# A change to a kernel

A Trainium2 kernel in raw Bass. Each change is traced through the code before it is run; then its result is given, and at the end why.

## The inputs

From the reference program:

~~~python
D_MODEL = 1024
BATCH = 1
SEQ = 1024
DEPTH = 2
SSM_HEADS = 16
SSM_HEAD_DIM = 64
SSM_INNER = SSM_HEADS * SSM_HEAD_DIM
SSM_GROUPS = 2
SSM_STATE = 128
SSM_CONV = 5
SSM_CHUNK = 128
SSM_XBC = SSM_INNER + 2 * SSM_GROUPS * SSM_STATE
POOL_WIDTH = D_MODEL
POOL_WINDOWS = (2, 4, 8, 16)
POOL_GROUP = POOL_WIDTH // len(POOL_WINDOWS)
EVEN_IN = SSM_INNER + SSM_XBC + 2 * SSM_HEADS + POOL_WIDTH
EVEN_MIX = SSM_INNER + POOL_WIDTH
ATT_HEADS = 8
ATT_HEAD_DIM = 64
ATT_BLOCK = 128
REL_BUCKETS = 32
REL_MAX_DIST = 128
FF = 2816
FF_CONV = 3
EPS = 1e-6
N_EVEN = (DEPTH + 1) // 2
N_ODD = DEPTH // 2
kernel_name = 'hybrid_ssd_pool_diffattn_encoder'
~~~

The reference program's inputs, by name, type and shape:

~~~text
x: float32 [1, 1024, 1024]
c: float32 [1, 1024]
norm_g: float32 [2, 4, 1024]
w_ada: float32 [2, 1024, 6144]
b_ada: float32 [2, 6144]
e_w_in: float32 [1, 1024, 3616]
e_conv_w: float32 [1, 5, 1536]
e_conv_b: float32 [1, 1536]
e_dt_bias: float32 [1, 2, 16]
e_a_log: float32 [1, 2, 16]
e_d_skip: float32 [1, 16]
e_ssm_norm: float32 [1, 1024]
e_pool_w: float32 [1, 4, 256, 256]
e_pool_scale: float32 [1, 1024]
e_w_out: float32 [1, 2048, 1024]
o_w_qkv: float32 [1, 1024, 3072]
o_lam_q1: float32 [1, 64]
o_lam_k1: float32 [1, 64]
o_lam_q2: float32 [1, 64]
o_lam_k2: float32 [1, 64]
o_subln: float32 [1, 128]
o_w_o: float32 [1, 1024, 1024]
rel_table: float32 [32, 8]
f_w_up: float32 [2, 1024, 5632]
f_conv_w: float32 [2, 3, 2816]
f_conv_b: float32 [2, 2816]
f_w_down: float32 [2, 2816, 1024]
~~~

## The kernel

This version passes the check below. Parts that the changes do not touch are left out, as marked.

~~~python
from contextlib import ExitStack
import numpy as np
import concourse.bass as bass
from concourse import mybir
P = 128
SEQ = 1024
D = 1024
KT = D // P
CH = SEQ // P
HALF = 512
SSM_HEADS, SSM_HEAD_DIM, SSM_GROUPS, SSM_STATE = 16, 64, 2, 128
HPG = SSM_HEADS // SSM_GROUPS
SSM_XBC = 1024 + 2 * SSM_GROUPS * SSM_STATE
POOL_WINDOWS = (2, 4, 8, 16)
ATT_HEADS, ATT_DH = 8, 64
# ... lines 16 to 25 left out
P_BADA, P_C, P_SSMN, P_PSC, P_SUBLN = 0, 96, 104, 112, 120
P_NG, P_CW = 0, 64
P_FCW, P_FCB, P_CB = 0, 66, 110
# ... lines 29 to 33 left out
ADA_PE, ADA_DVE = (0, 1, 2, 4, 6), (3, 5, 7)
ADA_IN_XS = (1, 1, 1, 1, 1, 0, 1, 1, 1, 1, 1, 0)
def build(nc, io, out):
    ctx = ExitStack()
    with ctx:
        base = (nc.sbuf_base + 31) // 32 * 32
        KB = 1024
        def at(name, kb, shape, dt=F32):
            return nc.alloc_sbuf_tensor_at(name, shape, dt, offset=base + int(kb * KB))
# ... lines 43 to 56 left out
        xin = at("x_in", AR, [P, CH, D])
        rows = at("param_rows", AR + 32, [P, 4, P])
        onehot = at("onehot", AR + 34, [32, 2048])
        frow = at("bias_rows", AR + 34, [ATT_HEADS, 2048])
        relt = at("rel_table", AR + 42, [32, ATT_HEADS])
# ... lines 62 to 73 left out
        pool_w = at("pool_w", AR + 33, [P, 8, 256])
        edge = at("pool_edge", AR + 41, [P, 4, 16])
        dt_row = at("dt_rows", AR + 42, [P, SEQ])
        MS = AR + 82
# ... lines 78 to 86 left out
        lamv = at("lam_v", MS + 3.875, [P, 8])
# ... lines 88 to 95 left out
        pG = ctx.enter_context(nc.psum_tensor("psum_gemm", [P, 2, 1024], F32))
        pM = ctx.enter_context(nc.psum_tensor("psum_misc", [P, 2, 1024], F32))
        def scratch(name, shape):
            return nc.dram_tensor(name, shape, F32, kind="Internal").ap()
# ... lines 100 to 112 left out
        s_par, s_xin = sem("params_then_resident_loaded2"), [sem("x_then_resident_loaded0"), sem("x_then_resident_loaded1")]
        s_atl, s_lam, s_f, s_fc, s_fs = (sem("att_tables_then_resident_loaded3"), sem("lambda_steps"), sem("bias_rows_done"),
# ... lines 115 to 118 left out
        s_parT, s_parC = sem("params_transposed"), sem("params_copied")
        s_cs = sem("silu_c_done")
        s_xT, s_xC = sem("x_transposed"), sem("x_copied")
# ... lines 122 to 125 left out
        s_arow, s_arowC = sem("ada_row_done"), sem("ada_row_copied")
        s_sq, s_squ, s_std, s_rs, s_R = sem("squared"), sem("squares_summed"), sem("std_done"), sem("rstd_done"), sem("rstd_rows")
# ... lines 128 to 136 left out
        s_pconst = sem("pool_const_then_ffn_act_saved")
# ... lines 138 to 147 left out
        def load_unit(sp, u0, i, src):
            s, nk = u0 % 2, src.shape[1]
# ... lines 150 to 152 left out
        def split_hi(act, u0, i=0):
# ... lines 154 to 157 left out
            act.activation(w_hi[:, s], w_raw[:, s], ACT.Copy).then_inc(s_hi, 1)
# ... lines 159 to 217 left out
        def rows_pe(pe, e, h=None):
            pe.wait_ge(s_rs, one_b[e] + (h or 0) + 1)
            for c in range(CH) if h is None else half_cols(h):
                last = pe.transpose(pM[:, rows_slot(e), c * P:(c + 1) * P], rs[:, c:c + 1].to_broadcast([P, P]), ident[:])
            last.then_inc(s_R, 1)
        def std_act(act, e, h=None):
            c = slice(0, 8) if h is None else slice(4 * h, 4 * h + 4)
            act.wait_ge(s_squ, one_b[e] + (h or 0) + 1)
            act.activation(std[:, c], pM[:, 1, c], ACT.Sqrt, bias=eps[:, 0:1], scale=1.0 / D).then_inc(s_std, 1)
        def rstd_dve(dve, e, h=None):
            c = slice(0, 8) if h is None else slice(4 * h, 4 * h + 4)
            dve.wait_ge(s_std, one_b[e] + (h or 0) + 1)
# ... lines 230 to 248 left out
        def shift_act(act, e, u):
            act.wait_ge(s_used, u + 2)
            act.activation(cv[:].rearrange("p x b -> p (x b)"), shift_ps(e), ACT.Copy).then_inc(s_cv, 1)
# ... lines 252 to 283 left out
        def residual(who, eng, e, g, a=None, u=None):
# ... lines 285 to 299 left out
            elif who == "act":
                std_act(eng, e)
                if not last:
                    shift_act(eng, e, u)
                    for k in range(KT):
                        eng.wait_ge(s_resV, res_v(e, k))
                        eng.activation(Hf[:, k], X[:, k], ACT.Copy, scale=a(k)).then_inc(s_hf, 1)
# ... lines 307 to 343 left out
        def tail_first_pe(pe, e, u, dst):
            n = e // 2 - 1
            pe.wait_ge(s_wf, 32 * (n + 1))
            for h in range(2):
                c = (LO_H, HI_H)[h]
                pe.wait_ge(s_eva, EVA[e] + TAIL + 2 + 2 * h)
                for k in range(KT):
# ... lines 351 to 356 left out
                    if (h, k) == (0, 2):
                        pe.wait_ge(s_addV, add_v[e + 1])
                        pe.wait_ge(s_std, one_b[e] + 1)
# ... lines 360 to 371 left out
        def x_sums_pe(pe, e, h):
            pe.wait_ge(s_std, one_b[e])
# ... lines 374 to 379 left out
        def tail_act(act, e, u, a):
# ... lines 381 to 385 left out
            def unnormed(k, h):
                c = (LO_H, HI_H)[h]
                act.wait_ge(s_resV, RES[e] + KT * h + k + 1)
                act.activation(Hf[:, k, c], X[:, k, c], ACT.Copy, scale=a(k)).then_inc(s_hf, 1)
# ... lines 390 to 449 left out
                step(k, 0)
            split_lo(dve, u + 1)
            for k in range(KT):
                step(k, 1)
                if k:
                    x_square(k, 0)
                if k >= 3:
                    x_square(k - 2, 1)
            x_square(6, 1)
            x_square(7, 1)
            shift_dve(dve, e)
        def lo_pool(n):
            return 0
        lo_base = [sum(KT - lo_pool(m) for m in range(n)) for n in range(6)]
        def norm(who, eng, e, src, a, b, between=None, after_first=None):
            between = between or (lambda eng: None)
            n = splits[e]
            np = lo_pool(n)
            def lo(k, done):
                eng.wait_ge(s_nh, KT * n + k + 1)
                if b and who == "pool":
                    eng.wait_ge(s_nt, k + 1)
                if b and who == "dve":
                    i = eng.scalar_tensor_tensor(Hl[:, k], O[:, k], b(k), Hh[:, k].bitcast(F32), ALU.add, ALU.subtract)
                else:
                    i = eng.tensor_tensor(Hl[:, k], O[:, k], Hh[:, k].bitcast(F32), ALU.subtract)
                i.then_inc(done, 1)
            if who == "pe":
                if e == 0:
# ... lines 479 to 485 stand in the diff
                std_act(eng, e)
                between(eng)
                for k in range(KT):
                    eng.wait_ge(s_t1, t1_b[e] + k + 1)
                    if e:
                        eng.wait_ge(s_pair, KT * (e // 2 - 1) + k + 1)
                    if b:
                        eng.activation(Hh[:, k], O[:, k], ACT.Identity, bias=b(k)).then_inc(s_nh, 1)
                        if 1 <= k <= np:
                            eng.wait_ge(s_nh, KT * n + k)
                            eng.activation(O[:, k - 1], O[:, k - 1], ACT.Identity, bias=b(k - 1)).then_inc(s_nt, 1)
                    else:
# ... lines 498 to 503 stand in the diff
                for k in scale_dve(eng, e, src, a):
                    if not np and k:
                        lo(k - 1, s_nlV)
                    if k == 1 and after_first:
                        after_first(eng)
                for k in range(np or KT - 1, KT):
                    lo(k, s_nlV)
                eng.wait_ge(s_nlV, lo_base[n + 1])
                if np:
                    eng.wait_ge(s_nlP, np * (n + 1))
            else:
                between(eng)
                for k in range(np):
                    lo(k, s_nlP)
        def normed(pe, e, also=None):
            n = splits[e]
            np = lo_pool(n)
            def wait(k):
                if k < np:
                    pe.wait_ge(s_nlP, np * n + k + 1)
                else:
                    pe.wait_ge(s_nlV, lo_base[n] + k - np + 1)
                if also:
                    also(k)
            return wait
        def a_of(n):
            return lambda k: coef[:, n, k:k + 1]
        def mod_of(layer, which):
            return lambda k: mods[:, layer * 48 + which * 8 + k:layer * 48 + which * 8 + k + 1]
        def ada_owner(b):
            if b < ADA_START:
                return s_adaV, ADA_DVE.index(b) + 1
            return s_adaV, len(ADA_DVE) + b - ADA_START + 1
# ... lines 537 to 564 left out
        def ada_pe(pe, b):
            pe.wait_ge(*ada_owner(b))
            if b >= ADA_END:
                r = b - ADA_END
                pe.matmul(pG[0:NR, 0, 512:768], pick[:, NR - 1 - r:2 * NR - 1 - r], ada_part(b), start=(r == 0),
                          stop=(b == ADA_ALL - 1), skip_group_check=True).then_inc(s_red, 1)
                return
            if b >= ADA_START:
                r = b - ADA_START
                pe.matmul(pM[0:NR, 1, 512:768], pick[:, NR - 1 - r:2 * NR - 1 - r], ada_r[b % 2][:], start=(r == 0),
                          stop=(r == NR - 1), skip_group_check=True).then_inc(s_red, 1)
                return
            for m in range(2):
                last = pe.matmul(pM[:, 1, 512 + 2 * b + m:513 + 2 * b + m], ada_part(b)[:, m * P:(m + 1) * P],
                                 ones[:, 0:1], start=True, stop=True)
            last.then_inc(s_red, 1)
        def ada_load(sp, b):
            if b >= ADA_START + 2:
                sp.wait_ge(*ada_owner(b - 2))
            l, c = divmod(b * 256, 6 * D)
            sp.dma_start(ada_w[:, b % 2], unit_src(io["w_ada"][l], 0, 8, c, 256)).then_inc(s_adaL[b % 2], 16)
        w_in = io["e_w_in"][0]
        w_out = io["e_w_out"][0]
        def pool_tile(j):
            return 2 * (3 - j // 2) + j % 2
        def in_cols(u):
            if u < U_U:
                return 1024 + SSM_XBC + 32 - P
            if u < U_XS:
                return 1024 + SSM_XBC + 32 + pool_tile(u - U_U) * P
            if u < U_Z:
                return 1024 + (u - U_XS) * P
            return (u - U_Z) * P
        def ada_of(u):
            if u < U_U:
                return []
            if u < U_XS:
                return [ADA_START + u - U_U - 2] if u >= U_U + 2 else []
            if u < U_Z:
                b = ADA_XS + sum(ADA_IN_XS[:u - U_XS])
                return list(range(b, b + ADA_IN_XS[u - U_XS]))
            if u - U_Z < 5:
                return [ADA_Z + 2 * (u - U_Z), ADA_Z + 2 * (u - U_Z) + 1]
# ... lines 608 to 644 stand in the diff
                if u + 3 < U_OUTB:
# ... lines 646 to 651 stand in the diff
                    q = (u + 1 - U_XS) // 6 * 4
                    sp.dma_start(x_dram[q:q + 4].rearrange("k p s -> p k s"), X[:, q:q + 4]).then_inc(s_xsp, 16)
            stream_rest(sp)
        def stream_rest(sp):
            def pairs(u0, n, src):
                with sp.Fori(0, n // 2) as i:
                    for s in range(2):
                        load_unit(sp, u0 + s, i, src(2 * i + s))
            pairs(U_OUTB + 2, 6, lambda j: unit_src(w_out, 8, 8, (j + 2) * P, P))
            pairs(U_OUTA, 8, lambda j: unit_src(w_out, 0, 8, j * P, P))
            ffn_stream(sp, 0, U_FFN0)
            wq = io["o_w_qkv"][0]
            ge(sp, s_wl, RING)
            for v in range(3 * ATT_HEADS):
                if v == 2:
                    ge(sp, s_pp, RING - 1)
                    load_first(sp, 4, U_ATT, [unit_src(wq, 0, 8, c * P, P) for c in (8, 0)])
                if v == 4:
                    sp.wait_ge(s_resV, res_v(4, KT - 1))
                    sp.dma_start(x_dram.rearrange("k p s -> p k s"), X[:]).then_inc(s_xsp, 16)
                h, j = v // 3, v % 3
                load_unit(sp, U_ATT + v, 0, unit_src(wq, 0, 8, (h + 8 * (1, 0, 2)[j]) * P, P))
            for j in range(8):
                if j == 4:
                    sp.wait_ge(s_xsp, X_BACK + 16)
                    sp.wait_ge(s_ol, 2 * KT)
                    sp.dma_start(X[:], x_dram.rearrange("k p s -> p k s")).then_inc(s_xsp, 16)
                load_unit(sp, U_WO + j, 0, unit_src(io["o_w_o"][0], 0, 8, j * P, P))
            ffn_stream(sp, 1, U_FFN1)
        def ffn_stream(sp, layer, u0):
            L = layer
            wu, wd = io["f_w_up"][L], io["f_w_down"][L]
# ... lines 684 to 730 left out
            for x in range(RING):
# ... lines 732 to 753 left out
                        load_piece(m)
                for r in range(4, 44):
                    if r not in range(22, 26) and res_step(r - 4) == x:
                        load_resident(r)
                if x == 135:
                    ge(sp, s_xf, 48 * L + 16)
                    ge(sp, s_pp, RING * L + 7 * 17 + 3)
                    n = KT if L else 4
                    sp.dma_start(X[:, 0:n], x_dram[0:n].rearrange("k p s -> p k s")).then_inc(s_xf, 16)
                m = x - RING_UP
                for n, step in enumerate(LATE_AT):
                    if not L and m == step:
                        late_load(sp, ADA_END + n)
                if not L and m == LATE_END:
                    ge(sp, s_red, ADA_ALL + 1)
                    sp.dma_start(X[:, 4:KT], x_dram[4:KT].rearrange("k p s -> p k s")).then_inc(s_xf, 16)
                if x == 150:
                    for r in range(22, 26):
                        load_resident(r)
        def setup_pool(pool):
            pool.memset(ident[:], 0.0).then_inc(s_ident, 1)
            pool.memset(ones[:], 1.0).then_inc(s_ident, 1)
            pool.memset(eps[:], EPS).then_inc(s_ident, 1)
            pool.memset(pick[:], 0.0).then_inc(s_ident, 1)
            pool.wait_ge(s_ident, 4)
            pool.memset(pick[:, NR - 1:NR], 1.0).then_inc(s_ident, 1)
            pool.affine_select(out=ident[:], in_=ident[:], compare_op=ALU.not_equal, fill=1.0, base=0,
                               pattern=[[-1, P]], channel_multiplier=1).then_inc(s_ident, 1)
            pool.wait_ge(s_fc, 4)
# ... lines 783 to 790 stand in the diff
                if j % 4 == 0:
                    pe.wait_ge(s_xin[j // 4], 16)
                if j >= 2:
                    pe.wait_ge(s_xC, j - 1)
                for c in range(CH):
                    last = pe.transpose(pG[:, j % 2, c * P:(c + 1) * P], xin[:, c, j * P:(j + 1) * P], ident[:])
                last.then_inc(s_xT, 1)
                if j == 3:
                    pe.wait_ge(s_par, 16 * 11)
# ... lines 800 to 823 stand in the diff
                    act.activation(cs_c[:], par[:, 0, P_C:P_C + 8], ACT.Silu).then_inc(s_cs, 1)
                act.wait_ge(s_xC, k + 1)
# ... lines 826 to 834 stand in the diff
            def copies(j0, j1):
                for j in range(j0, j1):
                    dve.wait_ge(s_xT, j + 1)
                    dve.tensor_copy(X[:, j], pG[:, j % 2]).then_inc(s_xC, 1)
            copies(0, 4)
            dve.wait_ge(s_parT, 1)
            for t in range(4):
                dve.tensor_copy(par[:, t, 0:PR[t]], pM[:, 0, t * P:t * P + PR[t]]).then_inc(s_parC, 1)
            copies(4, KT)
            dve.wait_ge(s_atl, 96)
            lv = lamv[0:64, 0:4].rearrange("p (a b) -> p a b", b=2)
            dve.tensor_tensor(lamv[0:64, 4:6], lv[:, :, 0], lv[:, :, 1], ALU.mult).then_inc(s_lam, 1)
            for k in range(1, KT):
                if k >= 2:
                    dve.wait_ge(s_addV, k - 1)
                add_squares(dve, 0, 0, k, s_addV)
            dve.wait_ge(s_lexp, 1)
            dve.scalar_tensor_tensor(nlam[:, 0:1], nlam[:, 2:3], -LAM_INIT, nlam[:, 1:2], ALU.add, ALU.subtract
                                     ).then_inc(s_lam, 1)
            dve.wait_ge(s_parC, 4)
            dve.tensor_scalar(nlam[:, 4:5], par[:, 0, P_SUBLN:P_SUBLN + 1], 1.0 - LAM_INIT, None, ALU.mult
                              ).then_inc(s_lam, 1)
            ada_dve(dve, ADA_DVE[0])
        def ada_row_ps(n):
# ... lines 859 to 865 stand in the diff
                                 skip_group_check=True)
            last.then_inc(s_arow, 1)
        def ada_row_act(act, n):
            act.wait_ge(s_arow, max(n + 1, 2))
            act.activation(ada_row[0:1, n * 256:(n + 1) * 256], ada_row_ps(n), ACT.Copy).then_inc(s_arowC, 1)
        def ada_turn_pe(pe, n):
            b = ADA_PE[n]
            pe.wait_ge(s_arowC, n + 1)
            for m in range(2):
                last = pe.matmul(pM[:, 1, 512 + 2 * b + m:513 + 2 * b + m],
                                 ada_row[0:1, n * 256 + m * P:n * 256 + (m + 1) * P], ones[0:1, 0:1], start=True, stop=True,
# ... lines 877 to 896 stand in the diff
            for u in range(2):
                split_lo(dve, u)
            dve.wait_ge(s_red, ADA_START)
            dve.wait_ge(s_parC, 4)
            dve.tensor_tensor(mods[:, 0:16], pM[:, 1, 512:528], par[:, 0, 0:16], ALU.add).then_inc(s_mods, 1)
            dve.wait_ge(s_mods, 1)
            scale_coef(dve, 0, 0)
            dve.wait_ge(s_small, 1)
        def scale_coef(dve, layer, half):
            m = mods[:, layer * 48 + half * 24 + 8:layer * 48 + half * 24 + 16]
            g = par[:, 1, P_NG + layer * 32 + half * 16:P_NG + layer * 32 + half * 16 + 8]
            dve.scalar_tensor_tensor(coef[:, layer * 4 + half * 2], m, 1.0, g, ALU.add, ALU.mult).then_inc(s_small, 1)
        def gate_coef(dve, layer, half):
            m = mods[:, layer * 48 + half * 24 + 16:layer * 48 + half * 24 + 24]
            g = par[:, 1, P_NG + layer * 32 + half * 16 + 8:P_NG + layer * 32 + half * 16 + 16]
            dve.tensor_tensor(coef[:, layer * 4 + half * 2 + 1], m, g, ALU.mult).then_inc(s_small, 1)
        def ev_in_wait(pe, q, i=0):
            if q >= 2:
                pe.wait_ge(s_evin[q % 2], q // 2 + i)
        def inproj_pe(pe):
            def unit(u, hook=None):
                pe.wait_ge(s_lo, u + 1)
                ev_in_wait(pe, u)
                gemm_tile(pe, u, pG[:, u % 2], rh=Hh, rl=Hl, k_wait=hook).then_inc(s_used, 1)
            def pool_product(n):
                pe.wait_ge(s_pg, 2 * (n + 1))
                g = 3 - n
                for m in range(2):
                    for n in range(2):
                        q = 4 * (3 - g) + 2 * m + n
                        if q >= 3:
                            pe.wait_ge(s_ype, q - 2)
                        for k in range(2):
                            last = pe.matmul(pM[:, (q % 3) // 2, (q % 3) % 2 * HALF:(q % 3) % 2 * HALF + HALF],
                                             pool_w[:, 2 * g + k, m * P:(m + 1) * P],
                                             pg[:, k, n * HALF:(n + 1) * HALF], start=(k == 0), stop=(k == 1))
                        last.then_inc(s_ypm, 1)
            def hook_of(u):
                def hook(k):
                    if k == 4:
                        for b in ada_of(u - 2)[0 if U_XS <= u - 2 < U_Z else 1:]:
                            ada_pe(pe, b)
                    if k == 5 and u == U_XS:
                        pool_product(3)
                    if k == 7 and not U_XS <= u - 1 < U_Z:
                        for b in ada_of(u - 1)[:1]:
                            ada_pe(pe, b)
                    if U_Z <= u < U_Z + 4 and k in (2, 6):
                        xs_turn(pe, 2 * (u - U_Z) + k // 6)
                    if u == U_Z + 4 and k == 2:
                        dt_turn(pe)
# ... lines 948 to 954 stand in the diff
            for k in range(KT + PAIR_LAG):
                if k < KT:
# ... lines 957 to 962 stand in the diff
            for u in range(2, U_XS):
                unit(u, hook=hook_of(u))
                if u == 3:
                    pe.wait_ge(s_pconst, 32)
                if u >= 3 and u % 2 == 1:
                    pool_product((u - 3) // 2)
            for u in range(U_XS, U_OUTB):
                unit(u, hook=hook_of(u))
# ... lines 971 to 976 stand in the diff
            def yp_evac(q):
                g, m, n = 3 - q // 4, (q // 2) % 2, q % 2
                act.wait_ge(s_ypm, q + 1)
                t = (ca, tb)[q >= 12]
                if 4 <= q < 12 and n == 0:
                    act.wait_ge(s_yps[m], 16 * (q // 4))
                act.activation(t[:, m, n * HALF:(n + 1) * HALF],
                               pM[:, (q % 3) // 2, (q % 3) % 2 * HALF:(q % 3) % 2 * HALF + HALF], ACT.Copy,
                               scale=par[:, 0, P_PSC + 2 * g + m:P_PSC + 2 * g + m + 1]).then_inc(s_ype, 1)
            act.wait_ge(s_init, 4)
            for j in range(8):
                u = U_U + j
                act.wait_ge(s_used, u + 1)
                split_hi(act, u + 2)
                if j >= 2:
                    act.wait_ge(s_pg, j - 1)
                act.activation(up[:, j % 2, 8:8 + SEQ], pG[:, u % 2], ACT.Copy).then_inc(s_evin[u % 2], 1)
                if u >= 3 and u % 2 == 1:
                    for q in range(4):
                        yp_evac(4 * ((u - 3) // 2) + q)
            for q in range(4):
                yp_evac(12 + q)
            def silu(j):
                act.wait_ge(s_conv, j + 1)
                if j == 4:
                    act.wait_ge(s_dts, 48)
                act.activation(xbc[:, j], ca[:, j % 2], ACT.Silu).then_inc(s_silu, 1)
            for j in range(12):
                u, s = U_XS + j, j % 2
                act.wait_ge(s_used, u + 1)
                split_hi(act, u + 2)
                act.activation(cp[:, s, 2:2 + SEQ], pG[:, u % 2], ACT.Copy).then_inc(s_evin[u % 2], 1)
# ... lines 1009 to 1013 left out
                act.activation(ca[:, s], cp[:, s, 0:SEQ], ACT.Identity, bias=par[:, 2, P_CB + j:P_CB + j + 1],
                               scale=par[:, 1, P_CW + j:P_CW + j + 1]).then_inc(s_tap, 1)
                if j:
                    silu(j - 1)
            for j in range(8):
# ... lines 1019 to 1031 left out
                if j == 7:
                    act.wait_ge(s_cs2, 2)
                    act.activation(T2[0:32, :], pM[0:32, 0], ACT.Copy).then_inc(s_T2h, 1)
# ... lines 1035 to 1037 left out
        def inproj_dve(dve):
# ... lines 1039 to 1045 left out
            dve.wait_ge(s_pconst, 32)
            e = 0
            adds = 0
            for j in range(8):
# ... lines 1050 to 1056 left out
                dve.tensor_tensor(w[:, s, 8:16], w[:, s, 8:16], edge[:, g, 0:8], ALU.mult).then_inc(s_edge, 1)
                dve.tensor_tensor(w[:, s, SEQ:SEQ + 8], w[:, s, SEQ:SEQ + 8], edge[:, g, 8:16], ALU.mult
# ... lines 1059 to 1067 left out
            for j in range(12):
# ... lines 1069 to 1071 left out
                for k in range(1, 5):
                    if k > 1:
                        dve.wait_ge(s_cch, 3 * j + k - 1)
                    dve.scalar_tensor_tensor(ca[:, s], cp[:, s, k:k + SEQ], par[:, 1, P_CW + k * 12 + j:P_CW + k * 12 + j + 1],
# ... lines 1076 to 1095 left out
        def inproj_pool(pool):
# ... lines 1097 to 1100 left out
            for j in range(8):
# ... lines 1102 to 1105 left out
                for lv, (src, dst, off, lo, hi) in enumerate(((up, ta, None, 1, 1040), (ta, tb, 1, 2, 1039),
# ... lines 1107 to 1135 left out
        def load_tiles(pool, dst, dram, n=KT):
            for part, (k0, k1) in enumerate(((0, LOAD_A), (LOAD_A, n))):
# ... lines 1138 to 1171 left out
        def late_load(sp, b):
# ... lines 1173 to 1177 left out
            sp.dma_start(ada_wl[:, b % 2], unit_src(io["w_ada"][l], 0, 8, c, 256)).then_inc(s_late[b % 2], 16)
# ... lines 1179 to 1258 left out
        def ssd_loads(pool):
            pool.wait_ge(s_silu, 12)
            pool.dma_start(dtT[:], dt_dram).then_inc(s_sdl, 16)
            pool.dma_start(dskip[:], io["e_d_skip"].to_broadcast([P, 16])).then_inc(s_sdl, 16)
            pool.dma_start(dtb[:], io["e_dt_bias"].rearrange("a b c -> a (b c)").to_broadcast([P, 32])).then_inc(s_sdl, 16)
            pool.dma_start(alog[:], io["e_a_log"].rearrange("a b c -> a (b c)").to_broadcast([P, 32])).then_inc(s_sdl, 16)
        def ssd_consts(pool):
# ... lines 1266 to 1290 left out
            pool.tensor_copy(T2[64:128, :], mask[64:128, 0, P - 1:P].to_broadcast([64, SEQ])).then_inc(s_sc, 1)
            assert n + 4 == NC_CONST
# ... lines 1293 to 1338 left out
        def xs_copy(act, c):
# ... lines 1340 to 1342 left out
            act.activation(xS[:, c], pM[:, 0], ACT.Copy).then_inc(s_xsc[c % 2], 1)
        def softplus_act(act):
            act.wait_ge(s_sp, 2)
            act.activation(sp_[:, 2], sp_[:, 1], ACT.Exp, scale=-1.0).then_inc(s_spe, 1)
# ... lines 1347 to 1353 left out
        def scores_act(act, g):
            act.wait_ge(s_bt, g + 2)
            act.activation(Gm[:, g], pM[:, 1 - g], ACT.Copy).then_inc(s_gm, 1)
        sp_n = [0]
        def softplus_dve(dve, part):
# ... lines 1359 to 1364 left out
            if part == 0:
                dve.wait_ge(s_bt, 1)
                then(dve.tensor_tensor(v3, pM[:, 1, 0:256].rearrange("p (c h) -> p c h", c=CH),
                                       dtb[:].rearrange("p (o h) -> p o h", o=1).to_broadcast([P, CH, 32]), ALU.add))
# ... lines 1369 to 1382 left out
            na = alog[:].rearrange("p (o h) -> p o h", o=1).to_broadcast([P, CH, 32])
            then(dve.scalar_tensor_tensor(aS[:], dtS[:], -1.0, na, ALU.mult, ALU.mult))
            assert sp_n[0] == 17, sp_n
# ... lines 1386 to 1419 left out
        def diag_pe(pe):
# ... lines 1421 to 1438 left out
            for h in range(SSM_HEADS):
                for d in range(2):
# ... lines 1441 to 1445 left out
                    for n in range(2):
                        pe.matmul(diff(d)[:, n * HALF:(n + 1) * HALF], selR[:, hd:hd + 1].to_broadcast([P, P]),
                                  T2[:, n * HALF:(n + 1) * HALF], start=True, stop=False)
                    for n in range(2):
                        pick = pickR[:].rearrange("p (c h) -> p c h", h=8)[:, 4 * n:4 * n + 4, h % 8:h % 8 + 1]
                        pe.matmul(diff(d)[:, n * HALF:(n + 1) * HALF], csbT[:, 2 * d + h // 8],
                                  pick.to_broadcast([P, 4, P]), start=False, stop=False)
                    for n in range(2):
                        last = pe.matmul(diff(d)[:, n * HALF:(n + 1) * HALF], identR[:],
                                         maskR[:, d:d + 1].to_broadcast([P, 4, P]), start=False, stop=True)
# ... lines 1456 to 1479 left out
        def diag_pool(pool):
            pool.wait_ge(s_used, U_OUTB)
            load_tiles(pool, yp_in, yp_dram)
            pool.wait_ge(s_fs, 16)
            skew = bass.AP(tensor=f_dram.tensor, offset=P - 1, ap=[[2048, ATT_HEADS], [-1, P], [1, STRIP]])
            pool.dma_start(skew_dram, skew).then_inc(s_fs, 16)
# ... lines 1486 to 1511 left out
        def heads_of(t, c, d):
            return t[:, c, 16 * d:16 * d + 16].rearrange("p (h o) -> p h o", o=1).to_broadcast([P, 16, 64])
# ... lines 1514 to 1555 left out
        def off_act(act):
            for k in range(KT):
# ... lines 1558 to 1561 left out
                act.activation(Hh[:, k], yp_in[:, k], ACT.Copy).then_inc(s_oh, 1)
            for j in range(8):
# ... lines 1564 to 1567 left out
                act.activation(acc_o[:], outb_ps(j), ACT.Copy).then_inc(s_evb, 1)
# ... lines 1569 to 1632 left out
        def ssm_norm(k):
            return par[:, 0, P_SSMN + k:P_SSMN + k + 1]
# ... lines 1635 to 1679 left out
        def outa_act(act):
            act.wait_ge(s_used, U_OUTA)
            for k in range(KT):
                act.wait_ge(s_yz, k + 1)
                act.activation(Hh[:, k], O[:, k], ACT.Copy, scale=ssm_norm(k)).then_inc(s_nh, 1)
# ... lines 1685 to 1691 left out
            act.activation(row_f[:], pM[:, 1], ACT.Copy).then_inc(s_rowc, 1)
# ... lines 1693 to 1761 left out
        def unit_end(u):
            return RING_UP + max(m for m, piece in enumerate(PIECES) if piece[0] == u)
# ... lines 1764 to 1781 left out
        T1h, T1l, T2h, T2l = (at(n, 8 * i, [P, 4, HALF], F32R) for i, n in enumerate(("t1_hi", "t1_lo", "t2_hi", "t2_lo")))
# ... lines 1783 to 1788 left out
        res_x = [at(f"res_{16 + n}", o, [P, 2, HALF], F32R) for n, o in enumerate((AR + 28, AR + 32, 108, 116, 104, 112))]
# ... lines 1790 to 1803 left out
        s_gl, s_pl, s_rl, s_as = s_adaL, s_adaF, [*s_xin, s_par, s_atl], s_pconst
        START = {id(s): n for s, n in ((s_wh, 32), (s_wl, 16), (s_pp, 16), (s_cb, 16), (s_mul, 16), (s_th, 2), (s_rh, 4),
                                       (s_s1, 4), (s_c11, 8), (s_tr, 7), (s_tlV, 7), (s_rlV, 7), (s_dev, 7), (s_ps, 7),
                                       (s_tlO, 7), (s_rlP, 14), (s_t3, 20), (s_as, 32), (s_par, 176), (s_atl, 96), *((s, 224) for s in s_gl),
                                       (s_late[0], 15), (s_late[1], 14), *((s, 16) for s in (*s_pl, *s_xin)))}
# ... lines 1809 to 1824 left out
        def ring_hi(act, L, idx):
# ... lines 1826 to 1837 left out
            act.activation(Ah[:, idx % 7, 0:src.shape[1]], src, ACT.Copy).then_inc(s_wh, 1)
        def ring_lo(dve, L, idx):
            src = ring_src(L, idx)
            n = src.shape[1]
# ... lines 1842 to 1858 left out
        def res_hi(act, L, r):
            res_free(act, L, r)
            ge(act, s_rl[r % 4], 16 * (11 * L + r // 4 + 1))
            act.activation(resident(r % 22)[0], res_raw[:, r % 4], ACT.Copy).then_inc(s_rh, 1)
# ... lines 1863 to 1869 left out
        def x_turn(pe, n):
# ... lines 1871 to 1874 left out
            if n >= 2:
                ge(pe, s_xC, KT + n - 1)
# ... lines 1877 to 1879 left out
        def x_copy(act, n):
            ge(act, s_xT, KT + n + 1)
            act.activation(x_t[:, n], pG[:, n % 2].rearrange("p (c q) -> p c q", c=CH), ACT.Copy).then_inc(s_xC, 1)
        def gate_row_pe(pe):
            ge(pe, s_xC, 2 * KT)
            for k in range(KT):
                last = pe.matmul(pG[:, 0, k * P:(k + 1) * P], coef[:, 7, k:k + 1].to_broadcast([P, P]), ident[:],
# ... lines 1887 to 1890 left out
        def ffn_pe(pe, L, u0):
# ... lines 1892 to 1899 left out
            def product(idx, bank, right, ks, start, stop):
                slot = idx % 7
                ge(pe, s_wl, RING * L + idx + 1)
                for n, k in enumerate(ks):
# ... lines 1904 to 1956 left out
            for m, (u, q) in enumerate(PIECES):
# ... lines 1958 to 1973 left out
                if not L and m - 4 in LATE:
                    ada_pe(pe, ADA_END + LATE.index(m - 4))
# ... lines 1976 to 1983 left out
        def ffn_first_act(act, L, u0):
            ge(act, s_init, 10 + 4 * L)
            ge(act, s_pair, KT * (2 * L + 1))
            act.activation(gp[:, 1:1 + SEQ], pG[:, 0], ACT.Copy).then_inc(s_gev, 1)
            act.activation(v_raw[:], pG[:, 1], ACT.Copy).then_inc(s_raw, 1)
        def ffn_act(act, L, u0):
            b = mod_of(L, 3)
            def gate(t):
# ... lines 1992 to 1994 left out
                act.activation(gate_in(t)[:, 1:1 + SEQ], pG[:, 0], ACT.Copy).then_inc(s_gev, 1)
            def value(t):
# ... lines 1997 to 1999 left out
                act.activation(val[:], pG[:, 1], ACT.Copy).then_inc(s_vev, 1)
# ... lines 2001 to 2010 left out
            act.activation(T1h[:], O[:, 0:4, HI_], ACT.Copy).then_inc(s_th, 1)
# ... lines 2012 to 2028 left out
            act.activation(T4h, O[:, 4:8, LO_], ACT.Copy).then_inc(s_th, 1)
# ... lines 2030 to 2032 left out
            for x in range(RING):
                p, i = divmod(x, 7)
                g = PAIRS * L + p
                if x < RING_UP and i == 0:
# ... lines 2037 to 2039 left out
                    act.activation(s1_t[:], BANKS["a"], ACT.Copy).then_inc(s_s1, 1)
                if x < RING_UP and i == 4:
                    ge(act, s_pp, RING * L + x + 1)
                    act.activation(gp[:, 1:1 + HALF], BANKS["a"], ACT.Copy).then_inc(s_c11, 1)
# ... lines 2044 to 2055 left out
                if L and s == 47:
                    ge(act, s_R, one_b[8] + 1)
                    ge(act, s_as, 16 * 44)
                    act.activation(g_row[:], pG[:, 0], ACT.Copy).then_inc(s_raw, 1)
# ... lines 2060 to 2062 left out
                for k in range(KT):
# ... lines 2064 to 2066 left out
                    if L:
                        act.activation(pG[:, 0], O[:, k], ACT.Square, accum_out=ss[:, k:k + 1]).then_inc(s_sq, 1)
                        ge(act, s_sq, sq_b[8] + k + 1)
                        act.activation(std[:, k:k + 1], ss[:, k:k + 1], ACT.Sqrt, bias=eps[:, 0:1], scale=1.0 / D
                                       ).then_inc(s_std, 1)
# ... lines 2072 to 2081 left out
        def ffn_dve(dve, L, u0):
            b = mod_of(L, 3)
            cw = par[:, 2 + L, :]
            def conv_first_tap(t):
# ... lines 2086 to 2089 left out
                dve.tensor_scalar(out[:], src[:, 0:SEQ], cw[:, P_FCW + t:P_FCW + t + 1], par[:, 2, P_FCB + n:P_FCB + n + 1],
                                  ALU.mult, ALU.add).then_inc(s_fch, 1)
            def conv_rest(t):
# ... lines 2093 to 2095 left out
                dve.scalar_tensor_tensor(out[:], src[:, 1:1 + SEQ], cw[:, P_FCW + 22 + t:P_FCW + 23 + t], out[:],
                                         ALU.mult, ALU.add).then_inc(s_fch, 1)
                ge(dve, s_fch, 2 * n + 2)
                dve.scalar_tensor_tensor(out[:], src[:, 2:2 + SEQ], cw[:, P_FCW + 44 + t:P_FCW + 45 + t], out[:],
# ... lines 2100 to 2224 left out
        def finish(dve, c):
            ge(dve, s_dev, 16 + 8 + c + 1)
            if c == 0:
                ge(dve, s_raw, 5)
                ge(dve, s_xC, 2 * KT)
# ... lines 2230 to 2232 left out
            ge(dve, s_std, one_b[8] + c + 1)
# ... lines 2234 to 2259 left out
        qk = [[at(f"{n}{x}_{i}", (AR, 0)[i] + 4 * j, [P, SEQ], F32R)
               for j, (n, x) in enumerate((("q_", "hi"), ("q_", "lo"), ("k_", "hi"), ("k_", "lo")))] for i in range(2)]
# ... lines 2262 to 2327 left out
        def att_first_act(act):
            act.wait_ge(s_pair, 2 * KT)
            for j in range(2):
                act.activation(t_kq[j][:], pG[:, 1 - j], ACT.Copy, scale=(1.0, -ATT_DH ** -0.5)[j]).then_inc(s_raw, 1)
# ... lines 2332 to 2340 left out
        def att_pe(pe):
# ... lines 2342 to 2360 left out
            def scores(g):
# ... lines 2362 to 2368 left out
                for n in range(2):
                    for x, (q, k) in enumerate(((qh, kh), (ql, kh), (qh, kl))):
# ... lines 2371 to 2440 left out
        def att_act(act):
            def kq_hi(h, j, n):
                group_done(act, h, j, n)
                c = slice(n * HALF, (n + 1) * HALF)
                act.activation(qk[h % 2][(2, 0)[j]][:, c], bank(h, j, n), ACT.Copy, scale=(1.0, -ATT_DH ** -0.5)[j]
                               ).then_inc(s_kqh, 1)
            def v_copy(h, n):
# ... lines 2448 to 2452 left out
                act.activation(v_t[:, n * HALF:(n + 1) * HALF], bank(h, 2, n), ACT.Copy).then_inc(s_vt, 1)
# ... lines 2454 to 2456 left out
            def probs(g):
                s8 = g % 8
                for m in range(2):
                    act.wait_ge(s_add, 2 * g + m + 1)
                    t = E0[:, g % 3] if m == 0 else E1[:, g % 2]
                    act.activation(t, t, ACT.Exp, bias=mn[:, s8, m:m + 1], scale=-1.0, accum_out=sums[:, s8, m:m + 1]
                                   ).then_inc(s_pe, 1)
            def a_hi(g):
# ... lines 2465 to 2467 left out
                act.activation(aT[:, g % 2, 0], pG[:, 1].rearrange("p (c q) -> p c q", c=CH), ACT.Copy).then_inc(s_aTh, 1)
            def o_part(g):
# ... lines 2470 to 2473 left out
                act.activation(o_p[:, i], pG[:, 0, 256 * i + P:256 * i + 2 * P], ACT.Copy, scale=inv[:, g % 8, 0:1]
# ... lines 2475 to 2479 left out
            def o_std(h):
                act.wait_ge(s_osq, CH * (h + 1))
                act.activation(o_sd[:, h % 2], o_ss[:, h % 2], ACT.Sqrt, bias=eps[:, 0:1], scale=1.0 / P).then_inc(s_osd, 1)
            def v_hi(h):
                act.wait_ge(s_vT, h + 1)
                act.activation(v_hl[:, h % 2, :, 0], pG[:, 1].rearrange("p (c e) -> p c e", c=CH), ACT.Copy
                               ).then_inc(s_vh, 1)
            def o_copy(h):
                act.wait_ge(s_oT, h + 1)
                act.activation(v_t[:], pG[:, 1], ACT.Copy, scale=nlam[:, 4:5]).then_inc(s_oe, 1)
# ... lines 2490 to 2531 left out
        def o_hi(act, k):
            act.wait_ge(s_ord[k == 6], 16)
            act.activation(Hh[:, k], o_raw[:, k], ACT.Copy).then_inc(s_oh, 1)
        def att_dve(dve):
# ... lines 2536 to 2541 left out
            def add_bias(g):
                h, b = g // CH, g % CH
                for m in range(2):
# ... lines 2545 to 2552 left out
                    dve.tensor_tensor_reduce(out=t, in0=pM[:, m],
                                             in1=strip[h % 2][:, (CH - 1 - b) * P:(CH - 1 - b) * P + SEQ], scale=1.0,
# ... lines 2555 to 2625 left out
        def att_pool(pool):
# ... lines 2627 to 2630 left out
            pool.wait_ge(s_fs, 32)
# ... lines 2632 to 2634 left out
            for h in range(ATT_HEADS):
                pool.wait_ge(s_ors, h + 1)
                pool.tensor_tensor(o_t[:, h % 2], o_t[:, h % 2],
                                   o_rs[:, h % 2].rearrange("p (c o) -> p c o", o=1).to_broadcast([P, CH, P]), ALU.mult
# ... lines 2639 to 2672 left out
        def wo_act(act):
            act.wait_ge(s_oT, ATT_HEADS)
            act.activation(Hh[:, LAST], pG[:, 1], ACT.Copy, scale=nlam[:, 4:5]).then_inc(s_oh, 1)
# ... lines 2676 to 2755 left out
_INS = ['x', 'c', 'norm_g', 'w_ada', 'b_ada', 'e_w_in', 'e_conv_w', 'e_conv_b', 'e_dt_bias', 'e_a_log', 'e_d_skip',
        'e_ssm_norm', 'e_pool_w', 'e_pool_scale', 'e_w_out', 'o_w_qkv', 'o_lam_q1', 'o_lam_k1', 'o_lam_q2',
        'o_lam_k2', 'o_subln', 'o_w_o', 'rel_table', 'f_w_up', 'f_conv_w', 'f_conv_b', 'f_w_down']
def shape_tables():
# ... lines 2760 to 2764 left out
    onehot = (np.arange(32)[:, None] == bucket[None, :]).astype(np.float32)
    edge = np.zeros((4, 16), np.float32)
    pos = np.concatenate([np.arange(8), np.arange(SEQ - 8, SEQ)])
    for g, w in enumerate(POOL_WINDOWS):
        lo, hi = np.clip(pos - w // 2, 0, SEQ), np.clip(pos - w // 2 + w, 0, SEQ)
        edge[g] = w / (hi - lo).astype(np.float32)
    return {"bucket_onehot": onehot, "pool_edge": edge}
def kernel(**inputs):
# ... lines 2773 to 2775 left out
    arrays, io = {}, {}
    for name, a in [(n, inputs[n]) for n in _INS] + list(shape_tables().items()):
        a = np.ascontiguousarray(a)
        arrays[f"in_{name}"] = a
        io[name] = nc.dram_tensor(f"in_{name}", a.shape, mybir.dt.from_np(a.dtype), kind="ExternalInput").ap()
    out = nc.dram_tensor("out_0", (1, SEQ, D), F32, kind="ExternalOutput").ap()
    build(nc, io, out)
    r = _run(nc, [arrays], core_ids=[0])
    return r.results[0]["out_0"]
~~~

## The check

Each version is built for the chip and then run in the instruction-level simulator with its race detector on. The run must end, and the outputs must be finite and agree with the reference within bounds. A version can fail by a data race, a semaphore race, a deadlock, NaN or inf, wrong values, a read of memory that it has not written, or a refusal by the build. The simulator fills memory that was never written with NaN and refuses most reads of bytes that still belong to an earlier tile.

## Change 1, to the kernel above

~~~diff
--- before.py
+++ after.py
@@ -479,7 +479,6 @@
                     rows_pe(eng, e)
                 between(eng)
                 if e == 0:
-                    eng.wait_ge(s_fc, 4)
                     for _ in range(4):
                         eng.matmul(pG[:, 1, HALF:], X[:, 0, 0:P], X[:, 0, 0:HALF], start=True, stop=True)
             elif who == "act":
@@ -498,6 +497,8 @@
                         eng.activation(Hh[:, k], O[:, k], ACT.Copy).then_inc(s_nh, 1)
                     if k == 0 and after_first:
                         after_first(eng)
+                    if e == 0 and k >= 3 and k % 2:
+                        bias_act(eng, (k - 3) // 2)
             elif who == "dve":
                 rstd_dve(eng, e)
                 between(eng)
@@ -608,37 +609,14 @@
             return [ADA_Z + 10 + u - U_Z - 5] if u < U_OUTB - 1 else []
         block = ctx.enter_context(nc.Block())
         def sp_program(sp):
-            n_par = 0
-            def prow(tile, r0, ap):
-                nonlocal n_par
-                sp.dma_start(rows[r0:r0 + ap.shape[0], tile, :], ap).then_inc(s_par, 16)
-                n_par += 1
-            prow(0, P_BADA, io["b_ada"].rearrange("l (r c) -> (l r) c", c=P))
-            prow(0, P_C, io["c"].rearrange("a (r c) -> (a r) c", c=P))
-            prow(0, P_SSMN, io["e_ssm_norm"].rearrange("a (r c) -> (a r) c", c=P))
-            prow(0, P_PSC, io["e_pool_scale"].rearrange("a (r c) -> (a r) c", c=P))
-            prow(0, P_SUBLN, io["o_subln"])
-            prow(1, P_NG, io["norm_g"].rearrange("l j (r c) -> (l j r) c", c=P))
-            prow(1, P_CW, io["e_conv_w"][0].rearrange("j (r c) -> (j r) c", c=P))
-            prow(2, P_FCW, io["f_conv_w"][0].rearrange("j (r c) -> (j r) c", c=P))
-            prow(2, P_FCB, io["f_conv_b"].rearrange("l (r c) -> (l r) c", c=P))
-            prow(2, P_CB, io["e_conv_b"].rearrange("a (r c) -> (a r) c", c=P))
-            prow(3, P_FCW, io["f_conv_w"][1].rearrange("j (r c) -> (j r) c", c=P))
-            assert n_par == 11
-            sp.dma_start(onehot[:], io["bucket_onehot"]).then_inc(s_atl, 16)
-            sp.dma_start(relt[:], io["rel_table"]).then_inc(s_atl, 16)
-            for n, nm in enumerate(("o_lam_q1", "o_lam_k1", "o_lam_q2", "o_lam_k2")):
-                sp.dma_start(lamv[0:64, n:n + 1], io[nm].rearrange("a (d o) -> (a d) o", o=1)).then_inc(s_atl, 16)
-            sp.wait_ge(s_xin[1], 16)
+            for n in range(2):
+                sp.dma_start(xin[:, :, n * HALF:(n + 1) * HALF],
+                             io["x"][0].rearrange("(c p) d -> p c d", p=P)[:, :, n * HALF:(n + 1) * HALF]
+                             ).then_inc(s_xin[n], 16)
             for n in range(ADA_START // 2):
                 sp.dma_start(ada_w0[:, n], unit_src(io["w_ada"][0], 0, 8, n * 512, 512)).then_inc(s_adaF[n], 16)
             for u in range(2):
                 load_unit(sp, u, 0, unit_src(w_in, 0, 8, in_cols(u), P))
-            sp.wait_ge(s_xC, KT)
-            sp.wait_ge(s_fs, 16)
-            sp.dma_start(pool_w[:], io["e_pool_w"][0].rearrange("g (k p) d -> p (g k) d", p=P)).then_inc(s_pconst, 16)
-            sp.dma_start(edge[:], io["pool_edge"].rearrange("(o g) e -> o g e", o=1).to_broadcast([P, 4, 16])
-                         ).then_inc(s_pconst, 16)
             load_unit(sp, 2, 0, unit_src(w_in, 0, 8, in_cols(2), P))
             sp.wait_ge(s_nlV, KT)
             for u in range(0, U_OUTB):
@@ -646,6 +624,12 @@
                     load_unit(sp, u + 3, 0, unit_src(w_in, 0, 8, in_cols(u + 3), P))
                 elif u + 3 < U_OUTB + 2:
                     load_unit(sp, u + 3, 0, unit_src(w_out, 8, 8, (u + 3 - U_OUTB) * P, P))
+                if u == 0:
+                    sp.wait_ge(s_fs, 16)
+                    sp.dma_start(pool_w[:], io["e_pool_w"][0].rearrange("g (k p) d -> p (g k) d", p=P)
+                                 ).then_inc(s_pconst, 16)
+                    sp.dma_start(edge[:], io["pool_edge"].rearrange("(o g) e -> o g e", o=1).to_broadcast([P, 4, 16])
+                                 ).then_inc(s_pconst, 16)
                 for b in ada_of(u + 1) if u + 1 < U_OUTB else ():
                     ada_load(sp, b)
                 if U_XS <= u + 1 < U_Z and not ADA_IN_XS[u + 1 - U_XS]:
@@ -783,8 +767,17 @@
             pool.dma_start(f_dram, frow[:]).then_inc(s_fs, 16)
             pool.wait_ge(s_small, 1)
         PR = (121, 124, 122, 66)
-        def bias_ps(n):
-            return (pG[0:8, 1], pM[0:8, 0])[n // 2][:, (n % 2) * HALF:(n % 2) * HALF + HALF]
+        bias_ps = pM[0:8, 1, 0:HALF]
+        def bias_pe(pe, n):
+            if n:
+                pe.wait_ge(s_fc, n)
+            else:
+                pe.wait_ge(s_atl, 96)
+                pe.wait_ge(s_std, 1)
+            pe.matmul(bias_ps, relt[:], onehot[:, n * HALF:(n + 1) * HALF], start=True, stop=True).then_inc(s_f, 1)
+        def bias_act(act, n):
+            act.wait_ge(s_f, n + 2)
+            act.activation(frow[:, n * HALF:(n + 1) * HALF], bias_ps, ACT.Copy, scale=-1.0).then_inc(s_fc, 1)
         def setup_pe(pe):
             pe.wait_ge(s_ident, 6)
             for j in range(KT):
@@ -800,24 +793,38 @@
                     for t in range(4):
                         last = pe.transpose(pM[:, 0, t * P:t * P + PR[t]], rows[0:PR[t], t, :], ident[0:PR[t], 0:PR[t]])
                     last.then_inc(s_parT, 1)
+            pe.wait_ge(s_xC, KT - 1)
+            pe.wait_ge(s_cs, 1)
+            for n in range(2):
+                ada_row_pe(pe, n)
             pe.wait_ge(s_lam, 1)
             pe.matmul(pM[:, 1, 768:770], ones[0:64, :], lamv[0:64, 4:6], start=True, stop=True).then_inc(s_f, 1)
-            pe.wait_ge(s_atl, 96)
-            pe.wait_ge(s_xC, KT)
-            pe.wait_ge(s_parC, 4)
-            for n in range(4):
-                pe.matmul(bias_ps(n), relt[:], onehot[:, n * HALF:(n + 1) * HALF], start=True, stop=True).then_inc(s_f, 1)
-            pe.wait_ge(s_cs, 1)
-            for n in range(3):
-                ada_row_pe(pe, n)
+            ada_row_pe(pe, 2)
             pe.wait_ge(s_addV, KT - 1)
             sums_pe(pe, O[:, 0])
-            pe.wait_ge(s_fc, 4)
+            ada_row_pe(pe, 3)
         def setup_act(act):
-            for n in range(2):
-                act.dma_start(xin[:, :, n * HALF:(n + 1) * HALF],
-                              io["x"][0].rearrange("(c p) d -> p c d", p=P)[:, :, n * HALF:(n + 1) * HALF]
-                              ).then_inc(s_xin[n], 16)
+            n_par = 0
+            def prow(tile, r0, ap):
+                nonlocal n_par
+                act.dma_start(rows[r0:r0 + ap.shape[0], tile, :], ap).then_inc(s_par, 16)
+                n_par += 1
+            prow(0, P_BADA, io["b_ada"].rearrange("l (r c) -> (l r) c", c=P))
+            prow(0, P_C, io["c"].rearrange("a (r c) -> (a r) c", c=P))
+            prow(0, P_SSMN, io["e_ssm_norm"].rearrange("a (r c) -> (a r) c", c=P))
+            prow(0, P_PSC, io["e_pool_scale"].rearrange("a (r c) -> (a r) c", c=P))
+            prow(0, P_SUBLN, io["o_subln"])
+            prow(1, P_NG, io["norm_g"].rearrange("l j (r c) -> (l j r) c", c=P))
+            prow(1, P_CW, io["e_conv_w"][0].rearrange("j (r c) -> (j r) c", c=P))
+            prow(2, P_FCW, io["f_conv_w"][0].rearrange("j (r c) -> (j r) c", c=P))
+            prow(2, P_FCB, io["f_conv_b"].rearrange("l (r c) -> (l r) c", c=P))
+            prow(2, P_CB, io["e_conv_b"].rearrange("a (r c) -> (a r) c", c=P))
+            prow(3, P_FCW, io["f_conv_w"][1].rearrange("j (r c) -> (j r) c", c=P))
+            assert n_par == 11
+            act.dma_start(onehot[:], io["bucket_onehot"]).then_inc(s_atl, 16)
+            act.dma_start(relt[:], io["rel_table"]).then_inc(s_atl, 16)
+            for n, nm in enumerate(("o_lam_q1", "o_lam_k1", "o_lam_q2", "o_lam_k2")):
+                act.dma_start(lamv[0:64, n:n + 1], io[nm].rearrange("a (d o) -> (a d) o", o=1)).then_inc(s_atl, 16)
             for k in range(KT):
                 if k == 4:
                     act.wait_ge(s_parC, 4)
@@ -826,9 +833,6 @@
                 act.activation(O[:, k], X[:, k], ACT.Square).then_inc(s_sq, 1)
             act.wait_ge(s_f, 1)
             act.activation(nlam[:, 1:3], pM[:, 1, 768:770], ACT.Exp).then_inc(s_lexp, 1)
-            for n in range(4):
-                act.wait_ge(s_f, n + 2)
-                act.activation(frow[:, n * HALF:(n + 1) * HALF], bias_ps(n), ACT.Copy, scale=-1.0).then_inc(s_fc, 1)
             for n in range(3):
                 ada_row_act(act, n)
         def setup_dve(dve):
@@ -859,7 +863,7 @@
             return pG[0:1, 0, (0, 256, 512, 768, 0)[n]:(256, 512, 768, 1024, 256)[n]]
         def ada_row_pe(pe, n):
             w = ada_src(pe, ADA_PE[n])
-            if n >= 3:
+            if n == 4:
                 pe.wait_ge(s_arowC, 3)
             for k in range(KT):
                 last = pe.matmul(ada_row_ps(n), cs_c[:, k:k + 1], w[:, k], start=(k == 0), stop=(k == KT - 1),
@@ -877,20 +881,19 @@
                                  skip_group_check=True)
             last.then_inc(s_red, 1)
         def ada_first_pe(pe):
-            ada_row_pe(pe, 3)
             for n in range(3):
                 ada_turn_pe(pe, n)
+            ada_pe(pe, ADA_DVE[0])
             ada_row_pe(pe, 4)
-            ada_pe(pe, ADA_DVE[0])
             ada_turn_pe(pe, 3)
             ada_pe(pe, ADA_DVE[1])
+            ada_pe(pe, ADA_DVE[2])
             ada_turn_pe(pe, 4)
-            ada_pe(pe, ADA_DVE[2])
         def first_split_act(act):
             ada_row_act(act, 3)
-            ada_row_act(act, 4)
             split_hi(act, 0)
             split_hi(act, 1)
+            ada_row_act(act, 4)
         def first_mods_dve(dve):
             ada_dve(dve, ADA_DVE[1])
             ada_dve(dve, ADA_DVE[2])
@@ -948,7 +951,6 @@
                     if u == U_Z + 6 and k == 5:
                         cumsum_pe(pe)
                 return hook
-            pe.wait_ge(s_fc, 4)
             for q in range(2):
                 pe.wait_ge(s_lo, q + 1)
                 ev_in_wait(pe, q)
@@ -957,6 +959,8 @@
                     last = gemm_tile(pe, 0, pG[:, 0], rh=Hh, rl=Hl, k_wait=normed(pe, 0), ks=(k,))
                     if k == KT - 1:
                         last.then_inc(s_used, 1)
+                    if k % 2:
+                        bias_pe(pe, k // 2)
                 if k >= PAIR_LAG:
                     last = gemm_tile(pe, 1, pG[:, 1], rh=Hh, rl=Hl, k_wait=hook_of(1), ks=(k - PAIR_LAG,))
             last.then_inc(s_used, 1)
@@ -971,6 +975,7 @@
             for b in ada_of(U_OUTB - 2)[1:]:
                 ada_pe(pe, b)
         def inproj_act(act):
+            bias_act(act, 3)
             act.wait_ge(s_used, 1)
             act.activation(dt_row[96:128, :], pG[96:128, 0, :], ACT.Copy).then_inc(s_evin[0], 1)
             split_hi(act, 2)
~~~

### Trace

1. The diff, hunk by hunk.
- norm/pe: for e == 0 the `s_fc >= 4` wait before four filler matmuls into `pG[:, 1, HALF:]` goes.
- norm/act: `bias_act` 0, 1, 2 run at k = 3, 5, 7.
- sp_program: x loads come first. Parameter and table loads leave, as do the waits on `s_xin[1]`, `s_xC` and `s_fs`. `pool_w` and `edge` load at u = 0 after `s_fs >= 16`.
- bias: `bias_ps` becomes `pM[0:8, 1, 0:HALF]`, with new `bias_pe` and `bias_act`.
- setup_pe: rows 0 and 1, lambda matmul, row 2, sums, row 3. The `s_atl`, `s_parC` and `s_fc` waits go, and `s_xC` falls from 8 to 7.
- setup_act: it issues the parameter and table DMAs and drops the bias loop.
- ada_row_pe: the `s_arowC >= 3` wait is kept only for n == 4.
- ada_first_pe and first_split_act: reordered.
- inproj_pe: the `s_fc` wait goes and `bias_pe(0..3)` follow k = 1, 3, 5, 7.
- inproj_act: `bias_act(3)` comes first.

2. Bias counts. The lambda matmul makes `s_f` 1. `bias_pe(0)` after k = 1 makes it 2, and `bias_act(0)` waits `n + 2` = 2. `bias_act(0)` stands after Hh[3]. PE needs only `s_nlV >= 2` for k = 1, hence Hh[0] and Hh[1], which were issued before it.
Middle trip: `bias_pe(1)` after k = 3 needs `s_fc >= 1` and `s_nlV >= 4`, so Hh[3], issued before `bias_act(0)`. Last: `bias_pe(3)` needs `s_fc >= 3`, and `bias_act(2)` after Hh[7] waits `s_f >= 4`, given after k = 5. `bias_act(3)` waits 5. No cycle.

3. Does the later `s_fc = 4` block Pool or SP in a cycle? Pool waits `s_fc >= 4`, then stores frow. SP at u = 0 first loads unit 3, then waits `s_fs >= 16`. ACT reaches `s_init >= 4` only after `bias_act(3)`. PE asks for `s_pconst >= 32` at u == 3, after unit 3 was loaded. The printed lines close no loop. Pool's init lines are left out.

4. SBUF lifetimes. onehot and frow share AR+34..AR+42. `bias_act(n)` overwrites partitions 0:8 of block n after matmul n has read it, and matmul n+1 reads block n+1. pool_w covers AR+33..AR+41 and edge starts at AR+41. Both wait `s_fs`, which follows the frow store, every bias matmul and the rows transposes. dt_row starts at AR+42 beside relt, but the first write takes partitions 96:128 and relt has 0:32. `sp.wait_ge(s_fs, 16)` closes the reuse.

5. Bias PSUM. `pM[:, 1, 0:512]` also held the sums read by `std_act`. `bias_pe(0)` has `pe.wait_ge(s_std, 1)`. The next visible writer is pool_product q = 2 (q % 3 = 2, so slot 1, columns 0:512), behind `s_pconst >= 32` and so behind all four bias reads. The ada columns from 512 up are another bank. `rows_slot(0)` is left out.

6. The `s_xC` wait at 7. Tiles 0..6 are copied, and tile 7 is in `pG[:, 1]`. Rows go to `pG[0:1, 0, ...]`, last read for j = 6. Disjoint banks. The fillers in `pG[:, 1, HALF:]` follow rows_pe, whose `s_rs` comes from DVE after copy 7. The removed `s_parC` wait protected `pM[:, 0]` from the old bias matmuls; as for rows, DVE itself waits `s_parC >= 4` before it reaches rstd. Closed.

7. Moved DMAs. x signals `s_xin[n]` as before. Eleven transfers give `s_par` 176 and six give `s_atl` 96. `bias_pe(0)` waits the full 96, the parameter transposes 16 * 11. Counts hold.

8. Ada row banks. `ada_row_ps(n)` gives columns 0:256, 256:512, 512:768, 768:1024 and 0:256 of `pG[0:1, 0]`. A 2 KiB bank is 512 fp32, so rows 0 and 1 share one bank, rows 2 and 3 the next, and row 4 returns to the first. Row 4 waits `s_arowC >= 3`, so rows 0 and 1 are read. `ada_row_act(0)` waits `max(n + 1, 2)` = 2, so the first bank is not read while row 1 is written.

9. Is row 2's read kept apart from row 3's write? `ada_row_act(act, 2)` waits `s_arow >= 3`, which row 2 alone satisfies, and reads `pG[0:1, 0, 512:768]`. PE then runs `pe.wait_ge(s_addV, KT - 1)`, `sums_pe`, `ada_row_pe(pe, 3)`, which writes `pG[0:1, 0, 768:1024]`. The old `n >= 3` test made row 3 wait `s_arowC >= 3`, the completion of this very read. With `n == 4` it does not.

10. Does another wait supply that order? `s_addV = 7` comes from DVE adds that depend on ACT's squares. ACT issues the squares before the Exp and the three row copies, so they say nothing of copy 2. DVE's `s_lexp` wait comes after those adds. `ada_src` and `sums_pe` are not printed in full; their printed arguments are a weight block and `O[:, 0]`, neither produced by the row copies. The next `s_arowC` wait is in `ada_turn_pe(0)`, after row 3. Nothing visible orders the pair.

11. Does it matter with disjoint columns? The Trainium skill's PSUM page says that a TensorE write and a ScalarE read of one bank and 32-partition quadrant at once raise a collision even at disjoint columns. Both touch partition 0. Timing does not separate them: after the last square ACT has the Exp (a possible table load) and two row copies, while PE needs one DVE add and the sums, then issues eight row matmuls. Overlap is plausible.

12. The reordered tail. `ada_turn_pe(0..2)` need `s_arowC` up to 3, from setup. Turn 3 needs 4, from `ada_row_act(3)`. Row 4, issued before turn 3, writes the first bank while ACT may still read row 3 in the second. ACT splits units 0 and 1, then copies row 4, and turn 4 gets 5. `s_red` still totals 5 + 3 = 8, and DVE waits for ADA_START. No deadlock appears.

13. Weighing. The bias move and the DMA moves hold on the printed lines. The remaining fault is the lost wait: ACT's row 2 read and PE's row 3 write share a bank in setup with nothing between them. It is met early, and the values would otherwise be right. The forecast is a race report for a PSUM bank conflict; the reservation is an unseen wait inside `sums_pe` or `ada_src`.

Verdict before the run: it fails with a data race (chance of passing: 23 in 100).

### Result

The version failed with a data race.

~~~text
PsumBankConflict: PSUM bank conflict (core 0): Activation READ(psum_gemm) and the earlier PE WRITE(psum_gemm) both use PSUM bank 1, partitions 0-31, and nothing orders them: the earlier instruction is PE instruction #103 and engine Activation is only synchronized with PE instructions through #93.
Prior Instruction I-1593 :  PE Matmult out=[dt.float32@psum_gemm_set+768:[[2048, 1], [1, 256]]] in=[dt.float32@ada_w_first_68_set+8704:[[16384, 128], [1, 256]], dt.float32@silu_c_83_set+1:[[8, 128], [1, 1]]] start_tensor_calc=False stop_tensor_calc=False tile_size=(128, 32) tile_position=(0, 0) 
Current Instruction I-16198 : ACT Activation wait:S[ada_row_done]>=3 out=[dt.float32@ada_rows_first_65_set+512:[[1280, 1], [1, 256]]] in=[dt.float32@psum_gemm_set+512:[[2048, 1], [1, 256]], 0, 1, 0] func=ActivationFunctionType.Copy  update:S[ada_row_copied]++1
~~~

## Trying a fix

Step 9 found it: PE #103 is row 3's matmul, writing `psum_gemm` +768; I-16198 is `ada_row_act(act, 2)`, reading +512 after `s_arow` 3. The repair makes row 3 await `s_arowC` 3, which `n == 4` dropped; `n >= 3` also keeps row 4's wait.

~~~diff
--- before.py
+++ after.py
@@ -864,5 +864,5 @@
         def ada_row_pe(pe, n):
             w = ada_src(pe, ADA_PE[n])
-            if n == 4:
+            if n >= 3:
                 pe.wait_ge(s_arowC, 3)
             for k in range(KT):
~~~

Row 3 now follows the completion of all three setup row copies. ACT needs only `s_f` 1 and `s_arow` 3 for them, both given before PE's wait, so no cycle arises. No count changes, and row 4 meets the same value. The remaining risk is a fault the first stop hid: the bias work now runs beside the norm, and `rows_slot`, `s_init` and some buffer homes are left out. The printed waits favour a pass. Chance of passing: 84 in 100.

The patched version passed the check.

The pass confirms that the `s_arowC` wait orders the pair and that the rest of the change holds in this check; the patched version was not run on a chip. It cures the fault and gives up row 3's overlap with the setup copies. The same wait before `ada_row_pe(pe, 3)` in `setup_pe` would serve. The forecast's "ACT needs only" is too narrow: the squares ahead of the copies also wait for `s_parC` and `s_xC`, both met before PE passes `s_addV`.

## Why change 1 failed

Before the change, `if n >= 3: pe.wait_ge(s_arowC, 3)` held row 3 until ACT had copied row 2. The rule comes from the checker's message and the Trainium skill's PSUM page: a TensorE write and a ScalarE read on one bank and quadrant must be ordered, even at disjoint columns. By that page an overlap on the chip raises `PSUM_COLLISION` and can corrupt the read. Whether the two overlap in time on a chip was not measured.

The trace in hindsight. Steps 9 and 10 decided it and hold. Step 10 rested partly on left-out lines, `sums_pe` and `ada_src`; the result settles that doubt, since no wait there ordered the two. Step 11's timing was an estimate, and the check did not need it, because it reports missing order. The pass of the patched version supports steps 2 to 7 and 12 in the simulator only.

To carry over. When a wait on a PSUM evacuation is narrowed from several tiles to one, list the 2 KiB bank and the 32-partition quadrants of every tile and check that each write is still ordered, one way or the other, against the other engine's reads of the same bank and quadrant, disjoint columns included.
